# A change to a kernel

A Trainium2 kernel in Tile. Each change is traced through the code before it is run; then its result is given, and at the end why.

## The inputs

From the reference program:

~~~python
D_MODEL = 1024
BATCH = 1
SEQ = 512
DEPTH = 1
GRID_W = 64
CTX_LEN = 256
N_ADA = 6
DIFF_HEADS = 8
DIFF_DH = 64
Q_W = 2 * DIFF_HEADS * DIFF_DH
K_W = 2 * DIFF_HEADS * DIFF_DH
V_W = DIFF_HEADS * 2 * DIFF_DH
ATTN_OUT = V_W
Q_BLK = 128
ROPE_BASE = 10000.0
SGU_CHUNK = 128
SGU_GROUPS = 8
SGU_W = 1024
SGU_GROUP_W = SGU_W // SGU_GROUPS
Z_W = 2 * SGU_W
GATE_W = 2 * D_MODEL
IN_W = Q_W + K_W + V_W + Z_W + GATE_W
PEER_HEADS = 8
PEER_N_KEYS = 128
PEER_N_EXPERTS = PEER_N_KEYS * PEER_N_KEYS
PEER_TOPK = 16
PEER_PK_DIM = 128
PEER_Q_DIM = 2 * PEER_PK_DIM
PEER_BLK = 128
RMS_EPS = 1e-6
kernel_name = 'hybrid_diffattn_sgu_peer_dit_layer'
_drawn_inputs = setup_inputs
def setup_inputs(seed: int = 0) -> dict:
    key = jax.random.key(seed)
    ks = jax.random.split(key, 28)
    D = D_MODEL
    def nrm(k, shape, scale):
        return jax.random.normal(k, shape, jnp.float32) * scale
    return {
        'x': nrm(ks[0], (BATCH, SEQ, D), 1.0),
        'c': nrm(ks[1], (BATCH, D), 1.0),
        'ctx': nrm(ks[2], (BATCH, CTX_LEN, D), 1.0),
        'c_ctx': nrm(ks[3], (D,), 1.0),
        'w_ada': nrm(ks[4], (DEPTH, D, N_ADA * D), 0.2 * D ** -0.5),
        'b_ada': nrm(ks[5], (DEPTH, N_ADA * D), 0.02),
        'g_pre_mix': 1.0 + nrm(ks[6], (DEPTH, D), 0.02),
        'g_post_mix': 1.0 + nrm(ks[7], (DEPTH, D), 0.02),
        'g_pre_ffn': 1.0 + nrm(ks[8], (DEPTH, D), 0.02),
        'g_post_ffn': 1.0 + nrm(ks[9], (DEPTH, D), 0.02),
        'w_in': nrm(ks[10], (DEPTH, D, IN_W), D ** -0.5),
        'b_gate': nrm(ks[11], (DEPTH, GATE_W), 0.02),
        'lambda_q1': nrm(ks[12], (DEPTH, DIFF_DH), 0.1),
        'lambda_k1': nrm(ks[13], (DEPTH, DIFF_DH), 0.1),
        'lambda_q2': nrm(ks[14], (DEPTH, DIFF_DH), 0.1),
        'lambda_k2': nrm(ks[15], (DEPTH, DIFF_DH), 0.1),
        'subln_g': 1.0 + nrm(ks[16], (DEPTH, 2 * DIFF_DH), 0.02),
        'sgu_ln_g': 1.0 + nrm(ks[17], (DEPTH, SGU_W), 0.02),
        'sgu_ln_b': nrm(ks[18], (DEPTH, SGU_W), 0.02),
        'sgu_w': nrm(ks[19], (DEPTH, SGU_GROUPS, SGU_CHUNK, SGU_CHUNK), SGU_CHUNK ** -0.5),
        'sgu_b': 1.0 + nrm(ks[20], (DEPTH, SGU_GROUPS, SGU_CHUNK), 0.02),
        'w_branch_attn': nrm(ks[21], (DEPTH, ATTN_OUT, D), ATTN_OUT ** -0.5),
        'w_branch_sgu': nrm(ks[22], (DEPTH, SGU_W, D), SGU_W ** -0.5),
        'w_out': nrm(ks[23], (DEPTH, D, D), D ** -0.5),
        'peer_w_query': nrm(ks[24], (DEPTH, D, PEER_HEADS * PEER_Q_DIM), D ** -0.5),
        'peer_sub_keys': nrm(ks[25], (DEPTH, 2, PEER_N_KEYS, PEER_PK_DIM), PEER_PK_DIM ** -0.5),
        'peer_u': nrm(ks[26], (DEPTH, PEER_N_EXPERTS, D), D ** -0.5),
        'peer_v': nrm(ks[27], (DEPTH, PEER_N_EXPERTS, D), D ** -0.5),
    }
def setup_inputs(seed=0):
    import zlib
    import numpy as np
    out = dict(_drawn_inputs(seed))
    spreads = {}
    factors = {'g_pre_mix': 6.108,
     'g_post_mix': 7.556,
     'g_pre_ffn': 2.878,
     'g_post_ffn': 8.0,
     'b_gate': 8.0,
     'lambda_q1': 4.827,
     'lambda_k1': 2.951,
     'lambda_q2': 8.0,
     'lambda_k2': 4.675,
     'subln_g': 8.0,
     'sgu_ln_g': 8.0,
     'sgu_ln_b': 8.0,
     'sgu_b': 8.0}
    for name, (base, spread) in spreads.items():
        noise = np.random.default_rng([zlib.crc32(name.encode()), seed]).standard_normal(out[name].shape)
        drawn = base * np.exp(spread * noise) if base else spread * noise
        out[name] = __import__('jax').numpy.asarray(drawn.astype(out[name].dtype))
    for name, factor in factors.items():
        out[name] = (out[name] * factor).astype(out[name].dtype)
    return out
~~~

## The kernel

This version passes the check below. Parts that the changes do not touch are left out, as marked.

~~~python
import math
from collections import deque
from contextlib import ExitStack
import numpy as np
import concourse.bacc as bacc
import concourse.bass as bass
import concourse.tile as tile
from concourse import mybir
from concourse.bass_utils import run_bass_kernel_spmd
from concourse.masks import make_identity
F32 = mybir.dt.float32
F32R = mybir.dt.float32r
BF16 = mybir.dt.bfloat16
I32 = mybir.dt.int32
U32 = mybir.dt.uint32
AF = mybir.ActivationFunctionType
ALU = mybir.AluOpType
AX = mybir.AxisListType
PSUM = bass.MemoryType.PSUM
DRAM = bass.MemoryType.DRAM
P = 128
D = 1024
T = 512
NX = 256
NC_ = 8
NT = 4
GRID_W = 64
TOPK = 16
NH = 8
EPS = 1e-6
LAM_INIT = 0.8 - 0.6 * math.exp(0.0)
NEG = -3.0e38
C_GPM, C_GPOM, C_GPF, C_GPOF, C_ADA, C_GATE, C_SUB = 0, 8, 16, 24, 32, 80, 96
N_COLS = 97
R_C, R_CC, R_LNG, R_LNB, R_SB, R_LAM = 0, 1024, 2048, 3072, 4096, 5120
N_ROWS = 5376
IDX_V, IDX_K, IDX_Q, IDX_ZU, IDX_ZV = 0, 8, 16, 24, 32
IDX_GS, IDX_BS, IDX_GA, IDX_BA, IDX_OUT, IDX_QRY = 40, 48, 56, 64, 72, 80
N_W = 96
NA = 1
NB = NT - NA
TB = NB * P
AHEAD = 3
GCH = 8
NBLK = 128
SPILL = 74
def body(ctx, nc, tc, a, out):
    cp = ctx.enter_context(tc.tile_pool(name="cp", bufs=1))
    sm = ctx.enter_context(tc.tile_pool(name="sm", bufs=4))
    dp = ctx.enter_context(tc.tile_pool(name="dp", bufs=1, space=DRAM))
    wp = ctx.enter_context(tc.tile_pool(name="wp", bufs=3))
    fs = ctx.enter_context(ExitStack())
    fp = fs.enter_context(tc.tile_pool(name="fp", bufs=1))
    hs = ExitStack()
    hp_ = hs.enter_context(tc.tile_pool(name="hp", bufs=1))
    ident = cp.tile([P, P], F32, name="ident")
    make_identity(nc, ident)
    ones = cp.tile([P, P], F32, name="ones")
    nc.vector.memset(ones, 1.0)
    mhalf = cp.tile([P, 1], F32, name="mhalf")
    nc.vector.memset(mhalf, -0.5)
    cols = cp.tile([P, N_COLS], F32, name="cols")
    nc.sync.dma_start(cols, a["cols"])
    xnew_d = dp.tile([NT, P, D], F32, name="xnew_d")
    gS_d = dp.tile([SPILL, P, TB], F32, name="gS_d")
    G_d = dp.tile([NBLK // GCH, P, TB, GCH], F32, name="G_d")
    def rsqrt(o, x, scale, eps):
        n = o.shape[-1]
        nc.vector.tensor_scalar(o, x, scale, eps, op0=ALU.mult, op1=ALU.add)
        nc.gpsimd.tensor_tensor(o, o, mhalf.to_broadcast([P, n]), op=ALU.pow)
    def bcast_row(dst, off, n):
        nc.sync.dma_start(dst, a["rows"][:, off:off + n].to_broadcast([P, n]))
    U_START, U_QRY = (2, 0), ((1, 3), (1, 3))
    n_ahead = SPILL + AHEAD
    LAST = (4, 5, 6, 7, 0, 1, 2, 3)
    def plan():
        for kind in ("w", "w2"):
# ... lines 78 to 106 left out
        for k, kind in enumerate(("q", "w")):
# ... lines 108 to 124 left out
    dest, ready, raws = {}, {}, {}
    RAWS, SPLITS = 4, 3
    state = {"load": 0, "split": 0}
    def w_load(i):
        kind, n = order[i]
        src = {"w": lambda: a["w"][n], "w2": lambda: a["w"][n], "q": lambda: a["w"][n], "a": lambda: a["wada"][n], "u": lambda: a["uT"][n],
               "v": lambda: a["uv"][n * P:(n + 1) * P, D:]}[kind]()
        r = wp.tile([P, D], F32, name="w_raw", tag="w_raw", bufs=RAWS)
        nc.sync.dma_start(r, src)
        raws[i] = r
    def w_split(i):
        r = raws.pop(i)
        if order[i][0] == "a":
            ready[i] = r
            return
        if order[i] in dest:
            hi, lo = dest[order[i]]
        else:
            hi = wp.tile([P, D], F32R, name="w_hi", tag="w_hi", bufs=3)
            lo = wp.tile([P, D], F32R, name="w_lo", tag="w_lo", bufs=3)
        nc.scalar.activation(hi, r, AF.Copy)
        eng = nc.gpsimd if order[i] in on_pool else nc.vector
        eng.tensor_tensor(lo, r, hi.bitcast(F32), op=ALU.subtract)
        ready[i] = (hi, lo)
    def w_ahead(loads, splits):
        while state["load"] < min(loads, len(order)):
            w_load(state["load"])
            state["load"] += 1
        while state["split"] < min(splits, len(order)):
            w_split(state["split"])
            state["split"] += 1
    def w_get(kind, n):
        i = place[kind, n]
        w_ahead(i + RAWS, i + SPLITS)
        return ready.pop(i)
    def mm3(ps, lh, ll, rh, rl, first, last):
        nc.tensor.matmul(ps, lh, rh, start=first, stop=False)
        nc.tensor.matmul(ps, lh, rl, start=False, stop=False)
        nc.tensor.matmul(ps, ll, rh, start=False, stop=last)
    hT = [hp_.tile([P, NC_, T], F32R, name=f"hT{k}") for k in range(2)]
    vnat = fp.tile([P, 6, D], F32, name="vnat", tag="big_a")
    zu_d = dp.tile([8, P, T], F32, name="zu_d")
    gs_d = dp.tile([5, P, T], F32, name="gs_d")
    ga_d = dp.tile([4, P, T], F32, name="ga_d")
    rc_d = dp.tile([1, NX], F32, name="rc_d")
    rows_d = dp.tile([4, D], F32, name="rows_d")
    mod = cp.tile([P, 2, 48], F32, name="mod")
    sil = [fp.tile([P, D], F32, name="sil0")]
    att = ExitStack()
    ap_ = att.enter_context(tc.tile_pool(name="attn1", bufs=1))
    hcT = [ap_.tile([P, NC_, NX], F32R, name=f"hcT{k}") for k in range(2)]
    ET = mybir.EngineType
    by_hand = {ET.Pool, ET.DVE, ET.Activation, ET.PE}
    with tc.manual_schedule(engines=by_hand), tc.tile_pool(name="st0", bufs=1) as s0, tc.tile_pool(name="st0w", bufs=4) as s0w:
        xT = s0.tile([P, NC_, T], F32, name="xT")
        cT = s0.tile([P, NC_, NX], F32, name="cT")
        for c in range(0, NC_, 2):
            nc.sync.dma_start(xT[:, c:c + 2], a["xT"][:, c:c + 2])
        sil.append(s0.tile([P, D], F32, name="sil1"))
        bcast_row(sil[0], R_C, D)
        sca = s0.tile([P, 2, 8], F32, name="sca")
        rb = [s0.tile([P, n], F32, name=f"rb{n}") for n in (T, NX)]
        ws, cn = {}, []
        def ada_load(c):
            for i in (8 + c, c):
                ws[i] = s0w.tile([P, D], F32, name="ada_w", bufs=8)
                nc.sync.dma_start(ws[i], a["wada"][i])
# ... lines 192 to 194 left out
        with tc.tile_pool(name="ps0", bufs=1, space=PSUM) as ps0:
            ssq = s0.tile([P, T], F32, name="ssq")
            for c in range(NC_):
# ... lines 198 to 200 left out
                sq = s0w.tile([P, T], F32, name="sq", bufs=2)
                nc.scalar.activation(sq, xT[:, c], AF.Square)
                nc.vector.tensor_tensor(ssq, ssq, sq, op=ALU.add)
            pss = ps0.tile([P, NT], F32, name="pss")
# ... lines 205 to 207 left out
            rx = s0.tile([P, NT], F32, name="rx")
            nc.vector.tensor_scalar(rx, pss, 1.0 / D, EPS, op0=ALU.mult, op1=ALU.add)
            nc.gpsimd.tensor_tensor(rx, rx, mhalf.to_broadcast([P, NT]), op=ALU.pow)
            pr = ps0.tile([P, T], F32, name="prb")
# ... lines 212 to 214 left out
        def ctx_norm():
            rc = s0.tile([P, 2], F32, name="rc")
            for i in range(2):
                nc.scalar.activation(cn[i], cn[i], AF.Square, accum_out=rc[:, i:i + 1])
            rsqrt(rc, rc, 1.0 / D, EPS)
            nc.sync.dma_start(rc_d.rearrange("o (i p) -> p (o i)", p=P), rc)
            nc.sync.dma_start(rb[1], rc_d.to_broadcast([P, NX]))
            nc.scalar.activation(sil[1], sil[1], AF.Silu)
        def dots(c, k):
            for i in (8 + c, c):
                junk = s0w.tile([P, D], BF16, name="ada_j", bufs=1)
                nc.vector.scalar_tensor_tensor(junk, ws[i], 1.0, sil[k], op0=ALU.mult, op1=ALU.mult,
                                               accum_out=mod[:, k, i:i + 1])
            both = mod[:, k, c:16:8]
            nc.vector.tensor_tensor(both, both, cols[:, C_ADA + c:C_ADA + 16:8], op=ALU.add)
            nc.vector.scalar_tensor_tensor(sca[:, k, c:c + 1], mod[:, k, 8 + c:9 + c], 1.0, cols[:, C_GPM + c:C_GPM + c + 1],
                                           op0=ALU.add, op1=ALU.mult)
        def norm(c, k):
            nc.gpsimd.tensor_tensor((xT, cT)[k][:, c], (xT, cT)[k][:, c], rb[k], op=ALU.mult)
        def modulate(c, k):
            src, dst = ((xT, hT), (cT, hcT))[k]
            nc.scalar.activation(src[:, c], src[:, c], AF.Identity, bias=mod[:, k, c:c + 1], scale=sca[:, k, c:c + 1])
            nc.scalar.activation(dst[0][:, c], src[:, c], AF.Copy)
            nc.gpsimd.tensor_tensor(dst[1][:, c], src[:, c], dst[0][:, c].bitcast(F32), op=ALU.subtract)
        with tc.tile_pool(name="psv", bufs=1, space=PSUM) as psv:
            def v_part(kind, src, tiles, row0, ahead):
                pv = [psv.tile([P, 512], F32, name=f"pv{i}") for i in range(2 * tiles)]
# ... lines 242 to 287 left out
            def ahead_ctx(c):
                if c == 0:
                    norm(NC_ - 2, 1)
                    norm(NC_ - 1, 1)
                    modulate(NC_ - 3, 1)
                    modulate(NC_ - 2, 1)
                    dots(NC_ - 1, 1)
                    modulate(NC_ - 1, 1)
            v_part("w", hT, NT, 0, ahead_x)
            v_part("w2", hcT, 2, NT, ahead_ctx)
    onat = fp.tile([P, NT, D], F32, name="onat", tag="big_b")
    with att, tc.tile_pool(name="at1", bufs=1) as a1, tc.tile_pool(name="at2", bufs=2) as a2, \
            tc.tile_pool(name="pss", bufs=1, space=PSUM) as pss, \
            tc.tile_pool(name="psp", bufs=2, space=PSUM) as psp, tc.tile_pool(name="psb", bufs=1, space=PSUM) as psb:
        lamr = a1.tile([P, 256], F32, name="lamr")
        bcast_row(lamr, R_LAM, 256)
        ld = a1.tile([P, 64], F32, name="ld")
        le = a1.tile([P, 2], F32, name="le")
# ... lines 306 to 309 left out
        nlam = a1.tile([P, 1], F32, name="nlam")
        nc.vector.tensor_tensor(nlam, le[:, 1:2], le[:, 0:1], op=ALU.subtract)
        nc.vector.tensor_scalar_add(nlam, nlam, -LAM_INIT)
        ropeC = a1.tile([P, T], F32, name="ropeC")
        nc.sync.dma_start(ropeC, a["rope"][0])
        ropeS = a1.tile([P, T], F32, name="ropeS")
        nc.sync.dma_start(ropeS, a["rope"][1])
        ENG_QR = nc.gpsimd
        ENG_KR = nc.vector
        ENG_QL = nc.gpsimd
        ENG_KL = nc.vector
        qs, ks, raws_ = {}, {}, {}
        later = []
        own = (slice(0, 64), slice(64, 128))
        def hi_lo(hi, lo, src, eng=nc.vector):
            nc.scalar.activation(hi, src, AF.Copy)
            eng.tensor_tensor(lo, src, hi.bitcast(F32), op=ALU.subtract)
        def proj(j):
            ks[j] = a2.tile([P, 2, 2, T + NX], F32R, name="ks")
            for part in (2, 0, 1):
# ... lines 330 to 332 left out
                ps = psp.tile([P, 512], F32, name="ps_proj")
# ... lines 334 to 342 left out
                raw = a2.tile([P, T], F32, name="rp_raw")
                nc.scalar.activation(raw, ps, AF.Copy)
                sw = a2.tile([P, T], F32, name="rp_sw", bufs=1)
# ... lines 346 to 351 left out
        def parts(j, part, ps):
# ... lines 353 to 363 left out
            qs[j] = a2.tile([P, 2, T], F32R, name="qs")
            ql = a2.tile([P, T], F32R, name="ql", bufs=1)
# ... lines 366 to 369 left out
        def plain(w, dst):
            wh, wl = w_get("w", w)
            ps = psp.tile([P, 512], F32, name="ps_proj")
            for c in range(NC_):
                w = slice(c * P, c * P + P)
                mm3(ps, wh[:, w], wl[:, w], hT[0][:, c], hT[1][:, c], c == 0, c == NC_ - 1)
            o = a2.tile([P, T], F32, name="plain")
            nc.scalar.activation(o, ps, AF.Copy)
            nc.sync.dma_start(dst, o)
        plains = [(IDX_ZU + g, zu_d[g]) for g in range(8)] + [(IDX_GS + n, gs_d[n]) for n in range(5)]
        def scores(j, t):
            ps = pss.tile([P, 2, T + NX], F32, name="ps_s")
# ... lines 382 to 387 left out
            mx = sm.tile([P, 2], F32, name="mx")
            nc.vector.reduce_max(mx, ps, axis=AX.X)
            nc.vector.tensor_scalar_mul(mx, mx, -0.125)
            E = a2.tile([P, 2, T + NX], F32, name="E")
            z = sm.tile([P, 2], F32, name="z", bufs=10)
# ... lines 393 to 395 left out
            rz = sm.tile([P, 2], F32, name="rz", bufs=10)
            nc.vector.reciprocal(rz, z)
            w = sm.tile([P, 1], F32, name="wz")
# ... lines 399 to 402 left out
        def av_t(j, t, E, rz):
            pt = psb.tile([P, 6, P], F32, name="ps_t", bufs=1)
            for k in range(6):
                nc.tensor.transpose(pt[:, k], E[:, 0, k * P:k * P + P], ident)
            aT = a2.tile([P, 6, P], F32, name="aT")
            nc.scalar.activation(aT[:, 0:3], pt[:, 0:3], AF.Copy)
            nc.vector.tensor_copy(aT[:, 3:6], pt[:, 3:6])
            return j, t, aT, rz
        def av(j, t, aT, rz):
            if t == 0:
                st["o"] = psb.tile([P, NT, P], F32, name="ps_o", bufs=1)
                st["ss"] = sm.tile([P, NT], F32, name="o_ss", bufs=2)
                st["rz"] = sm.tile([P, NT], F32, name="o_rz", bufs=2)
# ... lines 416 to 419 left out
            junk = a2.tile([P, P], F32, name="o_j")
            nc.scalar.activation(junk, po[:, t], AF.Square, scale=rz[:, 0:1], accum_out=st["ss"][:, t:t + 1])
            if t == NT - 1:
                r = sm.tile([P, NT], F32, name="o_r", bufs=2)
# ... lines 424 to 432 left out
        AV_AT = 1.4
        PER = 6.6
# ... lines 435 to 461 left out
    mg = [fp.tile([P, NC_, T], F32R, name="mg0", tag="big_a"), None]
    with tc.tile_pool(name="sg1", bufs=1) as s1, tc.tile_pool(name="sg2", bufs=2) as s2:
        vln = s1.tile([P, NT, D], F32, name="vln", tag="x16")
        lng = s1.tile([P, D], F32, name="lng")
        lnb = s1.tile([P, D], F32, name="lnb")
        sgb = s1.tile([P, 8, P], F32, name="sgb")
        wsT = s1.tile([P, 8, P], F32, name="wsT")
        big = [s1.tile([P, NC_, T], F32R, name=f"sT{k}", tag=f"big{k}") for k in range(2)]
        with tc.tile_pool(name="pz", bufs=1, space=PSUM) as pzp, tc.tile_pool(name="pu", bufs=2, space=PSUM) as pu:
            us = {}
            def z_u(g):
                us[g] = s2.tile([P, T], F32, name="u_g", bufs=3)
                nc.sync.dma_start(us[g], zu_d[g])
                nc.scalar.activation(us[g], us[g], AF.Gelu)
            LN_POOL = 0
            ZU = 2
            zs = s1.tile([P, NT, 2], F32, name="zs")
            for half in range(2):
                pz = [pzp.tile([P, 512], F32, name=f"pz{t}") for t in range(NT)]
# ... lines 481 to 499 left out
            for t in range(NT):
                v = vln[:, t]
                s = sm.tile([P, 1], F32, name="ln_s")
                nc.vector.tensor_tensor(s, zs[:, t, 0:1], zs[:, t, 1:2], op=ALU.add)
                nc.vector.tensor_scalar_mul(s, s, -1.0 / D)
                junk = s2.tile([P, D], BF16, name="ln_j", bufs=1)
                ss = sm.tile([P, 1], F32, name="ln_ss")
# ... lines 507 to 512 left out
            def product(w, src, name):
                wh, wl = w_get("w", w)
                pg = pu.tile([P, T], F32, name=name)
                for c in range(NC_):
                    w = slice(c * P, c * P + P)
                    mm3(pg, wh[:, w], wl[:, w], src[0][:, c], src[1][:, c], c == 0, c == NC_ - 1)
                return pg
            def gate_logits(k, n, away=None):
                pg = product((IDX_GS, IDX_GA)[k] + n, hT, "ps_g")
                g = gates[k, n] = s2.tile([P, T], F32, name="gate", bufs=6)
                nc.scalar.activation(g, pg, AF.Copy)
                if away is not None:
                    nc.sync.dma_start(away, gates.pop((k, n)))
            def gate(k, n, away):
                if (k, n) not in gates:
                    gates[k, n] = s2.tile([P, T], F32, name="gate", bufs=6)
                    nc.sync.dma_start(gates[k, n], away[n])
                b = C_GATE + 8 * (1 - k) + n
                nc.scalar.activation(gates[k, n], gates[k, n], AF.Sigmoid, bias=cols[:, b:b + 1])
                return gates.pop((k, n))
            def mix(g):
                u = us.pop(g)
                pm = pu.tile([P, NT, P], F32, name="ps_m")
                for t in range(NT):
                    nc.tensor.matmul(pm[:, t], vln[:, t, g * P:g * P + P], wsT[:, g], start=True, stop=True)
                m = s2.tile([P, NT, P], F32, name="m_g", bufs=1)
                nc.vector.tensor_tensor(m, pm, sgb[:, g:g + 1].to_broadcast([P, NT, P]), op=ALU.add)
                mf = m.rearrange("p a b -> p (a b)")
                nc.vector.tensor_tensor(mf, mf, u, op=ALU.mult)
                nc.scalar.activation(big[0][:, g], mf, AF.Copy)
                nc.vector.tensor_tensor(big[1][:, g], mf, big[0][:, g].bitcast(F32), op=ALU.subtract)
# ... lines 544 to 551 left out
            msgu = s1.tile([P, NC_, T], F32, name="msgu", tag="x16")
            def ada_late(i):
                w = w_get("a", i)
                junk = s2.tile([P, D], BF16, name="ln_j", bufs=1)
                nc.vector.scalar_tensor_tensor(junk, w, 1.0, sil[0], op0=ALU.mult, op1=ALU.mult,
                                               accum_out=mod[:, 0, i:i + 1])
# ... lines 558 to 563 left out
            oT = [s1.tile([P, NC_, T], F32R, name=f"oT{k}", tag=f"big{k}") for k in range(2)]
            subg = s1.tile([P, 1], F32, name="subg")
            nc.vector.tensor_scalar_mul(subg, cols[:, C_SUB:C_SUB + 1], 1.0 - LAM_INIT)
            for j in range(NH):
                po = pu.tile([P, T], F32, name="ps_ot", tag="ps_m")
# ... lines 569 to 575 left out
            mg[1] = fp.tile([P, NC_, T], F32R, name="mg1", tag="big_b")
# ... lines 577 to 591 left out
            pm = pu.tile([32, P], F32, name="pm_rows", tag="ps_m")
            nc.tensor.transpose(pm, m[:, 16:48], ident)
            mrow = s2.tile([32, P], F32, name="mrow", bufs=1)
            nc.scalar.activation(mrow, pm, AF.Copy)
            nc.sync.dma_start(rows_d.rearrange("k (c p) -> (k c) p", p=P), mrow)
    hs.close()
    late = ctx.enter_context(tc.tile_pool(name="late", bufs=1, side="right"))
    h2B = [late.tile([P, NC_, TB], F32R, name=f"h2B{k}") for k in range(2)]
    h2A = [late.tile([P, D], F32, name=f"h2A{t}") for t in range(NA)]
    eidx = late.tile([P, NA, P], I32, name="eidx")
    gate = late.tile([P, NT, P], F32, name="gate")
    psu = ctx.enter_context(tc.tile_pool(name="psu", bufs=2, space=PSUM))
    ctx.enter_context(tc.manual_schedule(engines=by_hand))
    with tc.tile_pool(name="o1", bufs=1) as o1, tc.tile_pool(name="o2", bufs=2) as o2:
        rowt = {}
        for i, k in enumerate(("gg1", "sh2", "gsc2")):
            t = o1.tile([P, D], F32, name=f"row_{k}")
            nc.sync.dma_start(t, rows_d[i:i + 1].to_broadcast([P, D]))
            rowt[k] = t
        w1 = [[o1.tile([P, D], F32R, name=f"wo{c2}{k}") for k in range(2)] for c2 in range(4)]
        for c2 in range(4):
            dest["w", IDX_OUT + 4 + c2] = w1[c2]
        y0 = o1.tile([P, NT, 512], F32, name="y0")
        ssy = o1.tile([P, NT, 2], F32, name="ssy")
        rowt["x"] = []
        with tc.tile_pool(name="py", bufs=1, space=PSUM) as pyp:
            py = [pyp.tile([P, 512], F32, name=f"py{t}") for t in range(NT)]
            for c2 in range(4):
                wh, wl = w_get("w", IDX_OUT + c2)
                for cc in range(2):
                    c = c2 * 2 + cc
                    r = slice(cc * 512, cc * 512 + 512)
                    for t in range(NT):
                        q = slice(t * P, t * P + P)
                        mm3(py[t], mg[0][:, c, q], mg[1][:, c, q], wh[:, r], wl[:, r], c == 0, c == NC_ - 1)
            for t in range(NT):
                nc.vector.tensor_copy(y0[:, t], py[t])
                junk = o2.tile([P, 512], BF16, name="y_j", bufs=1)
                nc.scalar.activation(junk, py[t], AF.Square, accum_out=ssy[:, t, 0:1])
            p1, xt, yn, h2, ss = {}, {}, {}, {}, {}
            def product_y(t):
                q = slice(t * P, t * P + P)
                p1[t] = pyp.tile([P, 512], F32, name="p1", bufs=2)
                for c in range(NC_):
                    if t == 0 and c % 2 == 0:
                        w_get("w", IDX_OUT + 4 + c // 2)
                    wh, wl = w1[c // 2]
                    r = slice((c % 2) * 512, (c % 2) * 512 + 512)
                    mm3(p1[t], mg[0][:, c, q], mg[1][:, c, q], wh[:, r], wl[:, r], c == 0, c == NC_ - 1)
            def norm_y(t):
                xt[t] = o2.tile([P, D], F32, name="x_nat")
                nc.sync.dma_start(xt[t], a["x"][t])
                junk = o2.tile([P, 512], BF16, name="y_j", bufs=1)
                nc.scalar.activation(junk, p1[t], AF.Square, accum_out=ssy[:, t, 1:2])
                r1 = sm.tile([P, 1], F32, name="r1")
                nc.vector.tensor_tensor(r1, ssy[:, t, 0:1], ssy[:, t, 1:2], op=ALU.add)
                rsqrt(r1, r1, 1.0 / D, EPS)
                yn[t] = o2.tile([P, D], F32, name="yn")
                for h, src in enumerate((y0[:, t], p1.pop(t))):
                    r = slice(h * 512, h * 512 + 512)
                    nc.vector.scalar_tensor_tensor(yn[t][:, r], src, r1, rowt["gg1"][:, r], op0=ALU.mult, op1=ALU.mult)
            def x_new(t):
                x, y = xt[t], yn[t]
                nc.vector.tensor_tensor(x, x, y, op=ALU.add)
                nc.sync.dma_start(xnew_d[t], x)
                ss[t] = sm.tile([P, 1], F32, name="ss2")
                nc.scalar.activation(y, x, AF.Square, accum_out=ss[t])
                rsqrt(ss[t], ss[t], 1.0 / D, EPS)
            def norm_h2(t):
                h2[t] = o2.tile([P, D], F32, name="h2") if t < NB else h2A[t - NB]
                nc.vector.scalar_tensor_tensor(h2[t], xt[t], ss[t], rowt["gsc2"], op0=ALU.mult, op1=ALU.mult)
                nc.vector.tensor_tensor(h2[t], h2[t], rowt["sh2"], op=ALU.add)
            def turn_h2(t):
                for half in range(2):
                    pt = pyp.tile([P, 4, P], F32, name="ps_h2t", tag=f"py{t % 2 * 2 + half}")
                    for c in range(4):
                        cc = half * 4 + c
                        nc.tensor.transpose(pt[:, c], h2[t][:, cc * P:cc * P + P], ident)
                    s = slice(half * 4, half * 4 + 4)
                    q = slice(t * P, t * P + P)
                    nc.scalar.activation(h2B[0][:, s, q], pt, AF.Copy)
                    nc.vector.tensor_tensor(h2B[1][:, s, q], pt, h2B[0][:, s, q].bitcast(F32), op=ALU.subtract)
            for t in range(NT):
                product_y(t)
                if t < NT - 1:
                    norm_y(t)
                    x_new(t)
                if t:
                    norm_h2(t - 1)
                if t > 1:
                    turn_h2(t - 2)
            turn_h2(NB - 1)
            norm_y(NT - 1)
            x_new(NT - 1)
            norm_h2(NT - 1)
    fs.close()
    ring = ctx.enter_context(tc.tile_pool(name="ring", bufs=AHEAD + 2))
    ge = ctx.enter_context(tc.tile_pool(name="ge", bufs=1))
    acc = [ge.tile([P, D], F32, name=f"acc{t}") for t in range(NA)]
    def u_pass(b):
        wh, wl = w_get("u", b)
        ps = psu.tile([P, TB], F32, name="ps_u")
        for c in range(NC_):
            w = slice(c * P, c * P + P)
            mm3(ps, wh[:, w], wl[:, w], h2B[0][:, c], h2B[1][:, c], c == 0, c == NC_ - 1)
        g = ring.tile([P, TB], F32, name="gS")
        nc.scalar.activation(g, ps, AF.Gelu)
        if b < SPILL:
            nc.sync.dma_start(gS_d[b], g)
            return None
        return g
    def gelu_back(b):
        if gS[b] is None:
            gS[b] = ring.tile([P, TB], F32, name="gS")
            nc.sync.dma_start(gS[b], gS_d[b])
    LEAD = 3
    ADV_Q = (2.2, 4.4)
    PICKS_G, PICKS_V = 0.2, 0.26
    RESERVE = 0
    UA = 1
    UB = 1
    G_TO = 42
    G_FROM = 12
# ... lines 715 to 717 left out
    def fetch(t, k):
        g = ge.tile([P, 2 * D], F32, name="uv", bufs=LEAD + 2)
        nc.gpsimd.indirect_dma_start(out=g, out_offset=None, in_=a["uv"],
                                     in_offset=bass.IndirectOffsetOnAxis(ap=eidx[:, t - NB, k:k + 1], axis=0))
        return t, k, g
    def activate(t, k, g):
        act = sm.tile([P, 1], F32, name="act")
        junk = ge.tile([P, D], BF16, name="dj")
        nc.vector.scalar_tensor_tensor(junk, g[:, :D], 1.0, h2A[t - NB], op0=ALU.mult, op1=ALU.mult, accum_out=act)
        nc.scalar.activation(act, act, AF.Gelu)
        nc.vector.tensor_tensor(act, act, gate[:, t, k:k + 1], op=ALU.mult)
        return t, k, g, act
    def accumulate(t, k, g, act):
        if k == 0:
            nc.vector.tensor_scalar_mul(acc[t - NB], g[:, D:], act)
        else:
            nc.vector.scalar_tensor_tensor(acc[t - NB], g[:, D:], act, acc[t - NB], op0=ALU.mult, op1=ALU.add)
    def gather_step():
        if pend[0] is not None:
            accumulate(*pend[0])
            pend[0] = None
        if len(coming) == LEAD or (coming and not steps):
            pend[0] = activate(*coming.pop(0))
        if steps:
            coming.append(fetch(*steps.pop(0)))
    def gather_to(share):
        while steps and n_steps - len(steps) < n_steps * share:
            gather_step()
    gS = {}
    with tc.tile_pool(name="k1", bufs=1, side="right") as k1:
        iota_i = k1.tile([P, P], I32, name="iota_i")
        nc.gpsimd.iota(iota_i, pattern=[[1, P]], base=0, channel_multiplier=0)
        iota = k1.tile([P, P], F32, name="iota")
        nc.vector.tensor_copy(iota, iota_i)
        iota16 = iota[:, :TOPK]
        keysT = k1.tile([P, 2, P], F32, name="keysT")
        nc.sync.dma_start(keysT, a["keysT"])
        val = [k1.tile([P, 16, TOPK], F32, name=f"val{t}") for t in range(NT)]
        idx = [k1.tile([P, 16, TOPK], U32, name=f"idx{t}") for t in range(NT)]
        rq = [k1.tile([P, 16], F32, name=f"rq{t}") for t in range(NT)]
        S = {}
        def top16(v, ix, src, n):
            rp = k1.tile([P, P], F32, name="rp", bufs=2)
            nc.vector.max(v[:, 0:8], src)
            nc.vector.match_replace(rp[:, :n], v[:, 0:8], src, NEG)
            nc.vector.max(v[:, 8:16], rp[:, :n])
            nc.vector.max_index(ix[:, 0:8], v[:, 0:8], src)
            nc.vector.max_index(ix[:, 8:16], v[:, 8:16], rp[:, :n])
        def sides(n, t):
            s = S.pop((n, t))
            for i in range(4):
                top16(val[t][:, n * 4 + i], idx[t][:, n * 4 + i], s[:, i], P)
                yield 1.1
        def merge(t, pool, ef):
            v = val[t].rearrange("p (h s) k -> p h s k", s=2)
            nc.vector.tensor_tensor(val[t], val[t], rq[t].unsqueeze(2).to_broadcast([P, 16, TOPK]), op=ALU.mult)
            cand = k1.tile([P, NH, 112], F32, name="cand")
# ... lines 775 to 780 left out
            best = k1.tile([P, NH, TOPK], F32, name="best")
            pos = k1.tile([P, NH, TOPK], U32, name="pos")
# ... lines 783 to 787 left out
            ij = k1.tile([P, 2, NH, TOPK], F32, name="ij")
            t0 = k1.tile([P, NH, TOPK], U32, name="t0")
            t1 = k1.tile([P, NH, TOPK], F32, name="t1")
# ... lines 791 to 800 left out
            idxf = k1.tile([P, 16, TOPK], F32, name="idxf")
# ... lines 802 to 804 left out
            for p in range(2):
                for hh in range(0, NH, 4):
                    eq = pool.tile([P, 4, TOPK, TOPK], F32, name="eq", bufs=1)
# ... lines 808 to 814 left out
                if p == 0:
                    z = sm.tile([P, NH], F32, name="gz")
# ... lines 817 to 820 left out
            if t >= NB:
                e = k1.tile([P, NH, TOPK], F32, name="e")
# ... lines 823 to 826 left out
        def next_u():
            if nu[0] < n_ahead:
                gS[nu[0]] = u_pass(nu[0])
                nu[0] += 1
        efs, done = {}, set()
        todo = deque(), deque()
        def rest(t):
            efs[t] = k1.tile([P, 2, NH, TOPK], F32, name="ef", bufs=2)
            yield from merge(t, k1, efs[t])
            done.add(t)
        def advance(us):
            while us > 0 and any(todo):
                q = todo[0] or todo[1]
                d = next(q[0], None)
                if d is None:
                    q.popleft()
                else:
                    us -= d
            return any(todo)
        with tc.tile_pool(name="pq", bufs=1, space=PSUM) as pq, \
                tc.tile_pool(name="kq", bufs=2, side="right") as k2:
            for _ in range(U_START[0]):
                next_u()
            hA = [[k2.tile([P, NC_, P], F32R, name=f"hA{t}{k}", bufs=1) for k in range(2)] for t in range(NA)]
            for t in range(NA):
                for half in range(2):
                    pT = pq.tile([P, 4, P], F32, name="ps_qT")
# ... lines 854 to 859 left out
            def h2T(k, c, t):
                return h2B[k][:, c, t * P:t * P + P] if t < NB else hA[t - NB][k][:, c]
            def scores_of(n, qn, tiles):
                ready_q = None
                for t in tiles + [None]:
                    if ready_q is not None:
                        u, qT = ready_q
                        psc = pq.tile([P, 4, P], F32, name="ps_sc")
                        for i in range(4):
                            nc.tensor.matmul(psc[:, i], qT[:, i], keysT[:, i % 2], start=True, stop=True)
                        S[n, u] = k1.tile([P, 4, P], F32, name="S", bufs=6)
# ... lines 871 to 874 left out
                    if t is not None:
                        pT = pq.tile([P, 4, P], F32, name="ps_qT")
                        for i in range(4):
                            nc.tensor.transpose(pT[:, i], qn[t][:, i], ident)
                        qT = k2.tile([P, 4, P], F32, name="qT")
                        nc.scalar.activation(qT, pT, AF.Copy)
                        ready_q = t, qT
                        for i in range(4):
                            junk = k2.tile([P, P], F32, name=f"qj{i % 2}", bufs=1)
# ... lines 884 to 890 left out
            for k, (kind, tiles) in enumerate((("q", [NB, 0]), ("w", [1, 2]))):
                for n in range(4):
                    ps = {t: pq.tile([P, 512], F32, name=f"ps_q{i}{n % 2}") for i, t in enumerate(tiles)}
# ... lines 894 to 905 left out
                    for t in tiles:
                        qn[t] = k2.tile([P, 4, P], F32, name="qn", bufs=4)
# ... lines 908 to 912 left out
        with tc.tile_pool(name="pg", bufs=3, space=PSUM) as pgp, tc.tile_pool(name="k2", bufs=2, side="right") as k2:
            stg = {}
            pks, oas, obs = {}, {}, {}
            def picks_of(t):
                while t not in pks:
                    while t not in done:
                        advance(1.0)
                    ef = efs.pop(t)
                    pt = pgp.tile([P, 3, P], F32, name="ps_pk", bufs=1)
                    for k in range(2):
                        nc.tensor.transpose(pt[:, k], ef[:, k].rearrange("p h k -> p (h k)"), ident)
                    nc.tensor.transpose(pt[:, 2], gate[:, t], ident)
                    pks[t] = k2.tile([P, 3, P], F32, name="pk")
                    nc.scalar.activation(pks[t], pt, AF.Copy)
                return pks[t]
            def one_hots_a(t, o, part):
                if part == 0:
                    pk = picks_of(t)
                    oas[t, o] = k2.tile([P, 8, P], F32, name="oh_a", bufs=3)
                    nc.gpsimd.tensor_tensor(oas[t, o], pk[:, 1, o * 8:o * 8 + 8].unsqueeze(2).to_broadcast([P, 8, P]),
                                            iota.unsqueeze(1).to_broadcast([P, 8, P]), op=ALU.subtract)
                else:
                    oa = oas[t, o]
                    nc.scalar.activation(oa, oa, AF.Square)
                    nc.scalar.activation(oa, oa, AF.Relu, scale=-1.0, bias=ones[:, 0:1])
            def one_hots_b(t, o):
                t0 = o * 8
                pk = picks_of(t)
                ob = obs[t, o] = k2.tile([P, 8, P], F32, name="oh_b")
                for i in range(8):
                    nc.vector.tensor_scalar(ob[:, i], iota, pk[:, 0, t0 + i:t0 + i + 1], pk[:, 2, t0 + i:t0 + i + 1],
                                            op0=ALU.is_equal, op1=ALU.mult)
            def gate_matrix(t, o):
                oa, ob = oas.pop((t, o)), obs.pop((t, o))
                if o % 2 == 0:
                    stg[0] = k2.tile([P, NBLK // GCH, 16, GCH], F32, name="stg")
                for q in range(2):
                    pG = pgp.tile([P, 4, P], F32, name="ps_G")
# ... lines 951 to 988 left out
    with tc.tile_pool(name="e1", bufs=2, side="right") as e1, \
            tc.tile_pool(name="po", bufs=1, space=PSUM) as pop:
        gg2 = e1.tile([P, D], F32, name="gg2", bufs=1)
        def finish(t, src, xn):
            ss = sm.tile([P, 2], F32, name="ss3")
            junk = e1.tile([P, D], BF16, name="dj2", bufs=1)
# ... lines 995 to 997 left out
            r = sm.tile([P, 1], F32, name="r3")
            nc.vector.tensor_tensor(r, ss[:, 0:1], ss[:, 1:2], op=ALU.add)
            rsqrt(r, r, 1.0 / D, EPS)
            o = e1.tile([P, D], F32, name="fin")
# ... lines 1002 to 1005 left out
        def x_back(t):
            xn = e1.tile([P, D], F32, name="xne", bufs=NT)
            nc.sync.dma_start(xn, xnew_d[t])
            return xn
        po = [pop.tile([P, D], F32, name=f"po{t}") for t in range(NB)]
        Gc = {}
        def g_load(c):
            if c < NBLK // GCH:
                Gc[c] = e1.tile([P, TB, GCH], F32, name="Gc")
                nc.sync.dma_start(Gc[c], G_d[c])
        def a_parts(b):
            at = e1.tile([P, TB], F32, name="at")
            nc.vector.tensor_tensor(at, gS.pop(b), Gc[b // GCH][:, :, b % GCH], op=ALU.mult)
            ah = e1.tile([P, TB], F32R, name="ah", bufs=3)
            nc.scalar.activation(ah, at, AF.Copy)
            al = e1.tile([P, TB], F32R, name="al", bufs=3)
            nc.vector.tensor_tensor(al, at, ah.bitcast(F32), op=ALU.subtract)
            return ah, al
        def v_pass(b, wh, wl, ah, al, ts, halves=range(2)):
            for t in ts:
                q = slice(t * P, t * P + P)
                for half in halves:
                    r = slice(half * 512, half * 512 + 512)
                    mm3(po[t][:, r], ah[:, q], al[:, q], wh[:, r], wl[:, r], b == 0, b == NBLK - 1)
# ... lines 1030 to 1083 left out
def kernel(x, c, ctx, c_ctx, w_ada, b_ada, g_pre_mix, g_post_mix, g_pre_ffn, g_post_ffn,
# ... lines 1085 to 1087 left out
    A = np.asarray
    x, ctx = A(x)[0], A(ctx)[0]
    w_in, w_out = A(w_in)[0], A(w_out)[0]
    def col(v):
        return A(v).reshape(-1, P).T
    def coltiles(w):
        n = w.shape[1] // P
        return w.reshape(8, P, n, P).transpose(2, 1, 0, 3).reshape(n, P, D)
    def rowhalves(w):
        n = w.shape[1] // 512
        return w.reshape(4, 2, P, n, 512).transpose(3, 0, 2, 1, 4).reshape(4 * n, P, D)
    q, k, v = w_in[:, :1024], w_in[:, 1024:2048], w_in[:, 2048:3072]
    zu, zv = w_in[:, 3072:4096], w_in[:, 4096:5120]
    ga, gs = w_in[:, 5120:6144], w_in[:, 6144:7168]
    w = np.concatenate([
        v.reshape(8, P, D), coltiles(k), coltiles(q), coltiles(zu), rowhalves(zv), coltiles(gs), coltiles(A(w_branch_sgu)[0]),
        coltiles(ga), coltiles(A(w_branch_attn)[0]), rowhalves(w_out), rowhalves(A(peer_w_query)[0])], axis=0)
    ins = {
        "x": x.reshape(NT, P, D),
        "ctx": ctx.reshape(2, P, D),
        "xT": x.T.reshape(NC_, P, T).transpose(1, 0, 2),
        "ctxT": ctx.T.reshape(NC_, P, NX).transpose(1, 0, 2),
        "cols": np.concatenate([col(g_pre_mix[0]), col(g_post_mix[0]), col(g_pre_ffn[0]), col(g_post_ffn[0]),
                                col(b_ada[0]), col(b_gate[0]), col(subln_g[0])], axis=1),
        "rows": np.concatenate([A(c)[0], A(c_ctx), A(sgu_ln_g)[0], A(sgu_ln_b)[0], A(sgu_b)[0].reshape(-1),
                                A(lambda_q1)[0], A(lambda_k1)[0], A(lambda_q2)[0], A(lambda_k2)[0]])[None],
        "wada": A(w_ada)[0].T.reshape(48, P, D),
        "w": w,
        "wsT": A(sgu_w)[0].transpose(2, 0, 1),
# ... lines 1117 to 1123 left out
    for name, arr in ins.items():
        arr = np.ascontiguousarray(arr)
        arrays["in_" + name] = arr
        aps[name] = nc.dram_tensor("in_" + name, arr.shape, mybir.dt.from_np(arr.dtype), kind="ExternalInput").ap()
    o = nc.dram_tensor("out_0", (NT, P, D), F32, kind="ExternalOutput").ap()
# ... lines 1129 to 1133 left out
~~~

## The check

Each version is built for the chip and then run in the instruction-level simulator with its race detector on. The run must end, and the outputs must be finite and agree with the reference within bounds. A version can fail by a data race, a semaphore race, a deadlock, NaN or inf, wrong values, a read of memory that it has not written, or a refusal by the build. The simulator fills memory that was never written with NaN and refuses most reads of bytes that still belong to an earlier tile. Tile gives a tile its slot at its first write; tiles of one tag take their slots in the order in which the code first writes them, while other ready work may be reordered; a deadlock over slots is found when the kernel is built.

## Change 1, to the kernel above

~~~diff
--- before.py
+++ after.py
@@ -153,9 +153,9 @@
         while state["split"] < min(splits, len(order)):
             w_split(state["split"])
             state["split"] += 1
-    def w_get(kind, n):
+    def w_get(kind, n, splits=SPLITS):
         i = place[kind, n]
-        w_ahead(i + RAWS, i + SPLITS)
+        w_ahead(i + RAWS, i + splits)
         return ready.pop(i)
     def mm3(ps, lh, ll, rh, rl, first, last):
         nc.tensor.matmul(ps, lh, rh, start=first, stop=False)
@@ -608,79 +608,63 @@
             t = o1.tile([P, D], F32, name=f"row_{k}")
             nc.sync.dma_start(t, rows_d[i:i + 1].to_broadcast([P, D]))
             rowt[k] = t
-        w1 = [[o1.tile([P, D], F32R, name=f"wo{c2}{k}") for k in range(2)] for c2 in range(4)]
-        for c2 in range(4):
-            dest["w", IDX_OUT + 4 + c2] = w1[c2]
-        y0 = o1.tile([P, NT, 512], F32, name="y0")
-        ssy = o1.tile([P, NT, 2], F32, name="ssy")
-        rowt["x"] = []
+        RING = 2
+        for c in range(RING, NC_):
+            dest["w", IDX_OUT + c] = [o1.tile([P, D], F32R, name=f"wo{c}{k}") for k in range(2)]
         with tc.tile_pool(name="py", bufs=1, space=PSUM) as pyp:
-            py = [pyp.tile([P, 512], F32, name=f"py{t}") for t in range(NT)]
-            for c2 in range(4):
-                wh, wl = w_get("w", IDX_OUT + c2)
-                for cc in range(2):
-                    c = c2 * 2 + cc
-                    r = slice(cc * 512, cc * 512 + 512)
-                    for t in range(NT):
-                        q = slice(t * P, t * P + P)
-                        mm3(py[t], mg[0][:, c, q], mg[1][:, c, q], wh[:, r], wl[:, r], c == 0, c == NC_ - 1)
-            for t in range(NT):
-                nc.vector.tensor_copy(y0[:, t], py[t])
-                junk = o2.tile([P, 512], BF16, name="y_j", bufs=1)
-                nc.scalar.activation(junk, py[t], AF.Square, accum_out=ssy[:, t, 0:1])
-            p1, xt, yn, h2, ss = {}, {}, {}, {}, {}
-            def product_y(t):
-                q = slice(t * P, t * P + P)
-                p1[t] = pyp.tile([P, 512], F32, name="p1", bufs=2)
-                for c in range(NC_):
-                    if t == 0 and c % 2 == 0:
-                        w_get("w", IDX_OUT + 4 + c // 2)
-                    wh, wl = w1[c // 2]
-                    r = slice((c % 2) * 512, (c % 2) * 512 + 512)
-                    mm3(p1[t], mg[0][:, c, q], mg[1][:, c, q], wh[:, r], wl[:, r], c == 0, c == NC_ - 1)
+            y, xt, yn, ss = {}, {}, {}, {}
+            wo = []
+            def product_y(c, tiles):
+                wh, wl = wo[c]
+                for t in tiles:
+                    q = slice(t * P, t * P + P)
+                    for half in range(2):
+                        r = slice(half * 512, half * 512 + 512)
+                        mm3(y[t][:, r], mg[0][:, c, q], mg[1][:, c, q], wh[:, r], wl[:, r], c == 0, c == NC_ - 1)
             def norm_y(t):
                 xt[t] = o2.tile([P, D], F32, name="x_nat")
                 nc.sync.dma_start(xt[t], a["x"][t])
-                junk = o2.tile([P, 512], BF16, name="y_j", bufs=1)
-                nc.scalar.activation(junk, p1[t], AF.Square, accum_out=ssy[:, t, 1:2])
+                yn[t] = o2.tile([P, D], F32, name="yn") if t < NB else h2A[t - NB]
                 r1 = sm.tile([P, 1], F32, name="r1")
-                nc.vector.tensor_tensor(r1, ssy[:, t, 0:1], ssy[:, t, 1:2], op=ALU.add)
+                nc.scalar.activation(yn[t], y[t], AF.Square, accum_out=r1)
                 rsqrt(r1, r1, 1.0 / D, EPS)
-                yn[t] = o2.tile([P, D], F32, name="yn")
-                for h, src in enumerate((y0[:, t], p1.pop(t))):
-                    r = slice(h * 512, h * 512 + 512)
-                    nc.vector.scalar_tensor_tensor(yn[t][:, r], src, r1, rowt["gg1"][:, r], op0=ALU.mult, op1=ALU.mult)
+                nc.vector.scalar_tensor_tensor(yn[t], y.pop(t), r1, rowt["gg1"], op0=ALU.mult, op1=ALU.mult)
             def x_new(t):
-                x, y = xt[t], yn[t]
-                nc.vector.tensor_tensor(x, x, y, op=ALU.add)
-                nc.sync.dma_start(xnew_d[t], x)
+                nc.vector.tensor_tensor(xt[t], xt[t], yn[t], op=ALU.add)
+                nc.sync.dma_start(xnew_d[t], xt[t])
                 ss[t] = sm.tile([P, 1], F32, name="ss2")
-                nc.scalar.activation(y, x, AF.Square, accum_out=ss[t])
+                nc.scalar.activation(yn[t], xt[t], AF.Square, accum_out=ss[t])
                 rsqrt(ss[t], ss[t], 1.0 / D, EPS)
             def norm_h2(t):
-                h2[t] = o2.tile([P, D], F32, name="h2") if t < NB else h2A[t - NB]
-                nc.vector.scalar_tensor_tensor(h2[t], xt[t], ss[t], rowt["gsc2"], op0=ALU.mult, op1=ALU.mult)
-                nc.vector.tensor_tensor(h2[t], h2[t], rowt["sh2"], op=ALU.add)
+                nc.vector.scalar_tensor_tensor(yn[t], xt[t], ss[t], rowt["gsc2"], op0=ALU.mult, op1=ALU.mult)
+                nc.vector.tensor_tensor(yn[t], yn[t], rowt["sh2"], op=ALU.add)
             def turn_h2(t):
-                for half in range(2):
-                    pt = pyp.tile([P, 4, P], F32, name="ps_h2t", tag=f"py{t % 2 * 2 + half}")
-                    for c in range(4):
-                        cc = half * 4 + c
-                        nc.tensor.transpose(pt[:, c], h2[t][:, cc * P:cc * P + P], ident)
-                    s = slice(half * 4, half * 4 + 4)
-                    q = slice(t * P, t * P + P)
-                    nc.scalar.activation(h2B[0][:, s, q], pt, AF.Copy)
-                    nc.vector.tensor_tensor(h2B[1][:, s, q], pt, h2B[0][:, s, q].bitcast(F32), op=ALU.subtract)
-            for t in range(NT):
-                product_y(t)
-                if t < NT - 1:
-                    norm_y(t)
-                    x_new(t)
-                if t:
-                    norm_h2(t - 1)
-                if t > 1:
-                    turn_h2(t - 2)
-            turn_h2(NB - 1)
+                pt = pyp.tile([P, NC_, P], F32, name="ps_h2t", tag="py1" if t < 2 else "py2")
+                for c in range(NC_):
+                    nc.tensor.transpose(pt[:, c], yn[t][:, c * P:c * P + P], ident)
+                q = slice(t * P, t * P + P)
+                nc.scalar.activation(h2B[0][:, :, q], pt, AF.Copy)
+                nc.vector.tensor_tensor(h2B[1][:, :, q], pt, h2B[0][:, :, q].bitcast(F32), op=ALU.subtract)
+            for t in range(2):
+                y[t] = pyp.tile([P, D], F32, name=f"py{t}")
+            for c in range(NC_):
+                wo.append(w_get("w", IDX_OUT + c, 2 if c == NC_ - 1 else SPLITS))
+                product_y(c, range(2))
+            for t in range(2):
+                norm_y(t)
+                x_new(t)
+            for t in range(2, NT):
+                y[t] = pyp.tile([P, D], F32, name="py2" if t == 2 else "py3", tag=f"py{2 if t == 2 else 0}")
+                for c in range(NC_):
+                    product_y(c, [t])
+                if t == 2:
+                    norm_h2(0)
+                    norm_h2(1)
+                    norm_y(2)
+                    x_new(2)
+                    norm_h2(2)
+            for t in range(NB):
+                turn_h2(t)
             norm_y(NT - 1)
             x_new(NT - 1)
             norm_h2(NT - 1)
@@ -1101,7 +1085,7 @@
     ga, gs = w_in[:, 5120:6144], w_in[:, 6144:7168]
     w = np.concatenate([
         v.reshape(8, P, D), coltiles(k), coltiles(q), coltiles(zu), rowhalves(zv), coltiles(gs), coltiles(A(w_branch_sgu)[0]),
-        coltiles(ga), coltiles(A(w_branch_attn)[0]), rowhalves(w_out), rowhalves(A(peer_w_query)[0])], axis=0)
+        coltiles(ga), coltiles(A(w_branch_attn)[0]), w_out.reshape(8, P, D), rowhalves(A(peer_w_query)[0])], axis=0)
     ins = {
         "x": x.reshape(NT, P, D),
         "ctx": ctx.reshape(2, P, D),
~~~

### Trace

1. The hunks, in order.
   - `w_get` gains `splits=SPLITS`, which sets how far `w_split` runs ahead in the `w_hi`/`w_lo` tags (3 slots each).
   - In pool `o1`, `w1`, `y0` and `ssy` go. `dest` now covers `IDX_OUT + 2` to `IDX_OUT + 7`, twelve F32R tiles.
   - In pool `o2`, `y_j` and `h2` go. `yn` keeps 2 slots, and `h2A` serves as `yn[3]`.
   - In PSUM, tags `py0`, `py1` and `py2` become two-bank tiles, and `p1` and `py3` go.
   - The order of products, norms and turns changes.
   - On the host, `rowhalves(w_out)` becomes `w_out.reshape(8, P, D)`.

2. Which weights are already split when `dest` is filled? If the preceding item is i0-1, its `w_get` split up to (i0-1)+3, exclusive: i0-1, c=0 and c=1. Those two sit in the ring. c=2 is index i0+2 and is still unsplit. `for c in range(RING, NC_)` with `RING = 2` therefore starts at exactly the first item that can be redirected. The body of `plan` is left out. The old code fetched the same eight indices in ascending order, so a contiguous run is the natural reading but is not shown.

3. Ring slots while `wo` keeps c=0 and c=1 alive.
   - `w_get` at c=0 splits c=2 into a dest tile, and the same holds up to c=5, which splits c=7.
   - At c=6, the limit i6+3 splits item i7+1, the first one after the output weights. It takes the third ring slot, that of an item before i0, whose product has already been issued.
   - At c=7, a default limit would split i7+2 and ask for a fourth ring tile. `2 if c == NC_ - 1 else SPLITS` gives i7+2, exclusive, so nothing new is split.
   - The next ring tile is requested by a later `w_get`, such as the first `u_pass`, which is issued after `product_y(7, [3])`. No cycle forms here.

4. Raw slots. At c=7 the loads reach i7+3 while i7+2 and i7+3 are unsplit, two of the four slots. The next `w_get` loads i7+4, three unsplit, then splits i7+2 and i7+3. The `w_raw` ring never runs short.

5. Weight layout. Entry c of `w_out.reshape(8, P, D)` is rows 128c to 128c+127, all 1024 columns. `product_y` pairs `mg[..][:, c, q]` with `wh[:, r]` for r = 0:512 and 512:1024, which is contraction chunk c for both output halves. The entry count stays 8, so `IDX_QRY` does not shift. The values agree with the old product.

6. PSUM space and groups. Each `[P, D]` F32 tile is 4096 bytes, 2 banks; three tags make 6. `psu` holds 2 tiles of 1536 bytes, one bank each. The total is 8 of 8. Each `mm3` writes 512 columns, one bank, and each half has its own bank, so a `start` at c=0 clears only its own group's bits, as the Trainium skill's page "PSUM — Partial Sum Buffer" describes for the zero region. A transpose block is 128 columns and does not cross a bank.

7. PSUM tag sequences.
   - `py0`: y[0], then y[3]. y[0] was last read in `norm_y(0)`.
   - `py1`: y[1], then the turns of tiles 0 and 1.
   - `py2`: y[2], then the turn of tile 2.
   - All these orders match the code, and every earlier reader is issued before the new first write.

8. SBUF. `o1` gains 49152-32768 bytes of weights and loses 8192 for `y0` and 32 for `ssy`. `o2` loses 8192 for `h2` and 1024 for `y_j`. The net change is -1056 bytes.

9. `x_nat` has 2 slots. xt[2] needs xt[0], whose last reader `norm_h2(0)` stands before `norm_y(2)`. xt[3] needs xt[1], read last in `norm_h2(1)`, also earlier. The stores to `xnew_d` are accessors too, and wait for nothing later.

10. `yn` has 2 slots, and yn[2] needs the slot of yn[0]. Here the last reader is `nc.tensor.transpose(pt[:, c], yn[t]...)` of `turn_h2(0)`, issued after `norm_y(2)`. Does that close a cycle? ScalarE stops at `nc.scalar.activation(yn[t], y[t], AF.Square, ...)` for t=2. VectorE stops after `norm_h2(1)`, and GpSimd before the t=2 `pow`. TensorE must still run the t=3 product and then the eight transposes of tile 0.

11. What those TensorE instructions need:
   - The y[3] slot, free after `norm_y(0)`.
   - All eight weights, split before the c=7 products.
   - `pt` in `py1`, free after `norm_y(1)`.
   - yn[0], final after `norm_h2(0)` on VectorE, ahead of its stop.

   None lies behind the stopped activation. TensorE finishes, yn[0] is freed, and ScalarE resumes. The turn of tile 1 then waits for the copy and subtract of tile 0, which stand behind `norm_y(2)`, `x_new(2)` and `norm_h2(2)`. Those need only y[2] and xt[2]. The stall is long but finite. The hand order covers each engine's own queue; nothing printed orders the engines against each other, so the builder can place the TensorE work first.

12. Operands. The t<3 norm reads one PSUM tensor, `y.pop(t)`, with SBUF `r1` and `gg1`, within the one-PSUM-input rule. GpSimd still sees only `r1` and `ss`. `accum_out=r1` over 1024 columns replaces the sum of two halves. `r1` and `ss2` have 4 slots each for four tiles.

13. In-place reuse of `yn`. It takes squares, then the normed y, then squares again after `xt` has absorbed y, then h2. Each step's reader precedes the next writer, and Tile orders them across engines. For t=3 the buffer is `h2A[0]`, ending as h2 through `norm_h2(3)`. `turn_h2` covers t=0..2, filling all of `h2B`. The lines that build `hA` are left out, but `h2A` keeps its meaning. No printed later line reads `h2`, `y0` or `rowt["x"]`.

14. Weighing. The riskiest access is the first write of yn[2], released only by TensorE work issued later. It is closed by `turn_h2(0)` needing just yn[0] and `py1`, both settled before the stall. The second is the ring, closed by the reduced split count at c=7. The hidden `plan` leaves a small doubt. The forecast is that the check passes.

Verdict before the run: it passes the check (chance of passing: 82 in 100).

### Result

The version passed the check.

## Why change 1 passed

A near version deadlocked:

~~~text
DeadlockException: Deadlock detected!
Tile w_hi_5425 (needed by I-5427, InstActivation from kernel.py::145) is waiting for a slot of tag 'w_hi' (without tag= or offset=, a tile's tag is its name) of pool 'wp' (bufs=3); all of that tag's slots are held by w_hi_5244, w_hi_5275, w_hi_5407.
Tile x_nat_5554 (needed by I-5555, InstDMACopy from kernel.py::626) is waiting for a slot of tag 'x_nat' (without tag= or offset=, a tile's tag is its name) of pool 'o2' (bufs=2); all of that tag's slots are held by x_nat_5473, x_nat_5487.
[cut]
~~~

From that version to this one:

~~~diff
--- before.py
+++ after.py
@@ -609,6 +609,6 @@
             nc.sync.dma_start(t, rows_d[i:i + 1].to_broadcast([P, D]))
             rowt[k] = t
-        KEPT = 6
-        for c in range(KEPT):
+        RING = 2
+        for c in range(RING, NC_):
             dest["w", IDX_OUT + c] = [o1.tile([P, D], F32R, name=f"wo{c}{k}") for k in range(2)]
         with tc.tile_pool(name="py", bufs=1, space=PSUM) as pyp:
~~~

The change keeps all eight `w_out` chunks alive until `product_y(c, [3])`, while `w_hi` and `w_lo` have three slots each. The rule comes from the look-ahead in the code: if the left-out `plan` places the eight chunks in one run, chunks c=0 and c=1 are split by earlier `w_get` calls, before `dest` is filled, so a `dest` entry for them is never used. Both stay in the ring.

`for c in range(RING, NC_)` with `RING = 2` puts c=2 to c=7 in tiles of their own. The item after them takes the third slot, and `2 if c == NC_ - 1 else SPLITS` stops a fourth request.

The near version used `range(KEPT)` with `KEPT = 6`, so only c=2 to c=5 really left the ring. Then c=6 took the third slot and c=7 found none. The message fits: `w_hi_5425` is likely c=7, and `w_hi_5244`, `w_hi_5275`, `w_hi_5407` are likely c=0, c=1, c=6.

The slot of c=0 frees only after its products for tiles 2 and 3. TensorE issues those after `product_y(7, range(2))`, which needs c=7. `y[0]` therefore never completes, `norm_h2(0)` never releases the first `x_nat`, and likely xt[2] is what waits as `x_nat_5554`.

On a chip. No chip run of this version is shown, and a pass in the simulator leaves that open.

The trace in hindsight. The forecast was right. Steps 2 and 3 decided it: the first redirected chunk is c=2, and the limit at c=7 splits nothing new. Their slot counts and the -1056 bytes of step 8 recount correctly.

Step 12 is false in "GpSimd still sees only `r1` and `ss`": `rsqrt` also gives it `mhalf`, and `w_split` gives it raw and hi tiles for items in `on_pool`. All are SBUF tiles, so its conclusion stands.

Steps 2 and 3 rest on the left-out `plan` for a contiguous run and for an item before i0 holding the third ring slot. The pass shows that the real order does not deadlock, and that the `yn[2]` wait of steps 10 and 11 resolves; it does not show those two details of `plan`, though the near version's message fits the contiguous run.

To carry over. When a change keeps prefetched tiles alive longer and moves some out of a ring, count which were already split before the redirect table is filled, and check that the kept ones plus the look-ahead fit the tag's slots.
